# A change to a kernel

A Trainium2 kernel in Tile for eight cores. Each change is traced through the code before it is run; then its result is given, and at the end why.

## The inputs

From the reference program:

~~~python
D_MODEL = 2048
BATCH = 1
SEQ = 512
DEPTH = 1
N_BRANCH = 4
BRANCH_WIDTH = D_MODEL // 4
LRU_WIDTH = BRANCH_WIDTH
LRU_BLOCKS = 8
LRU_BLOCK_DIM = LRU_WIDTH // LRU_BLOCKS
LRU_CONV = 4
LRU_C = 8.0
POOL_WIDTH = BRANCH_WIDTH
POOL_WINDOWS = (2, 4, 8, 16)
POOL_GROUPS = 4
POOL_GROUP_DIM = POOL_WIDTH // POOL_GROUPS
SCONV_WIDTH = BRANCH_WIDTH
SCONV_K = 3
ATTN_HEADS = 8
HEAD_DIM = BRANCH_WIDTH // ATTN_HEADS
ATTN_WIDTH = ATTN_HEADS * HEAD_DIM
Q_BLOCK = 128
D_FF = 4 * D_MODEL
EPS = 1e-6
IN_SIZES = (LRU_WIDTH, POOL_WIDTH, 3 * SCONV_WIDTH, 3 * ATTN_WIDTH, ATTN_HEADS, N_BRANCH * D_MODEL)
N_IN = sum(IN_SIZES)
kernel_name = "hybrid_gated_parallel_mixers"
_drawn_inputs = setup_float32
def setup_float32(seed: int = 0) -> dict:
    key = jax.random.key(0)
    ks = jax.random.split(key, 24)
    L, D, W = DEPTH, D_MODEL, BRANCH_WIDTH
    nrm = lambda k, shape, fan: jax.random.normal(k, shape, jnp.float32) * (fan ** -0.5)
    u = jax.random.uniform(ks[9], (L, LRU_WIDTH), jnp.float32, 0.9, 0.999)
    a0 = u ** (1.0 / LRU_C)
    return {
        "x": jax.random.normal(ks[0], (BATCH, SEQ, D), jnp.float32),
        "norm_mix_g": 1.0 + 0.1 * jax.random.normal(ks[1], (L, D), jnp.float32),
        "w_in": nrm(ks[2], (L, D, N_IN), D),
        "lru_conv_w": nrm(ks[3], (L, LRU_CONV, LRU_WIDTH), LRU_CONV),
        "lru_conv_b": 0.02 * jax.random.normal(ks[4], (L, LRU_WIDTH), jnp.float32),
        "lru_wr": nrm(ks[5], (L, LRU_BLOCKS, LRU_BLOCK_DIM, LRU_BLOCK_DIM), LRU_BLOCK_DIM),
        "lru_br": 0.02 * jax.random.normal(ks[6], (L, LRU_WIDTH), jnp.float32),
        "lru_wi": nrm(ks[7], (L, LRU_BLOCKS, LRU_BLOCK_DIM, LRU_BLOCK_DIM), LRU_BLOCK_DIM),
        "lru_bi": 0.02 * jax.random.normal(ks[8], (L, LRU_WIDTH), jnp.float32),
        "lru_lambda": jnp.log(a0) - jnp.log1p(-a0),
        "pool_w": nrm(ks[10], (L, POOL_GROUPS, POOL_GROUP_DIM, POOL_GROUP_DIM), POOL_GROUP_DIM),
        "pool_scale": 1.0 + 0.1 * jax.random.normal(ks[11], (L, POOL_WIDTH), jnp.float32),
        "sconv_w": nrm(ks[12], (L, SCONV_K, SCONV_WIDTH), SCONV_K),
        "q_norm_g": 1.0 + 0.1 * jax.random.normal(ks[13], (L, HEAD_DIM), jnp.float32),
        "k_norm_g": 1.0 + 0.1 * jax.random.normal(ks[14], (L, HEAD_DIM), jnp.float32),
        "forget_b": jax.random.uniform(ks[15], (L, ATTN_HEADS), jnp.float32, 1.0, 5.0),
        "w_branch": nrm(ks[16], (L, N_BRANCH, W, D), W),
        "w_out": nrm(ks[17], (L, D, D), D),
        "norm_mlp_g": 1.0 + 0.1 * jax.random.normal(ks[18], (L, D), jnp.float32),
        "w_mlp_up": nrm(ks[19], (L, D, D_FF), D),
        "w_mlp_down": nrm(ks[20], (L, D_FF, D), D_FF),
    }
def setup_float32(seed=0):
    import zlib
    import numpy as np
    out = dict(_drawn_inputs(seed))
    spreads = {}
    factors = {'lru_br': 45.046, 'lru_bi': 31.647, 'q_norm_g': 4.929, 'k_norm_g': 5.051}
    for name, (base, spread) in spreads.items():
        noise = np.random.default_rng([zlib.crc32(name.encode()), seed]).standard_normal(out[name].shape)
        drawn = base * np.exp(spread * noise) if base else spread * noise
        out[name] = __import__('jax').numpy.asarray(drawn.astype(out[name].dtype))
    for name, factor in factors.items():
        out[name] = (out[name] * factor).astype(out[name].dtype)
    return out
def setup_inputs():
    return {k: jnp.asarray(v).astype(jnp.bfloat16) for k, v in setup_float32(0).items()}
~~~

## The kernel

This version passes the check below.

~~~python
import contextlib
import numpy as np
import ml_dtypes
from concourse import mybir
import concourse.bass as bass
BF = mybir.dt.bfloat16
F32 = mybir.dt.float32
AF = mybir.ActivationFunctionType
OP = mybir.AluOpType
AX = mybir.AxisListType
AXS = ("core_a", "core_b", "hbm")
GROUPS = [list(range(8))]
PAT = "R p f -> S p R f"
EPS = 1e-6
def input_shard_spec():
    return {
        "x": (None, None, AXS),
        "norm_mix_g": (None, AXS),
        "norm_mlp_g": (None, AXS),
        "lru_conv_w": (None, None, AXS),
        "lru_conv_b": (None, AXS),
        "lru_br": (None, AXS),
        "lru_bi": (None, AXS),
        "lru_lambda": (None, AXS),
        "lru_wr": (None, AXS, None, None),
        "lru_wi": (None, AXS, None, None),
        "sconv_w": (None, None, AXS),
        "forget_b": (None, AXS),
        "w_branch": (None, None, None, AXS),
        "w_out": (None, None, AXS),
        "w_mlp_up": (None, None, AXS),
        "w_mlp_down": (None, None, AXS),
    }
def _consts():
    p = np.arange(128)[:, None]
    j = np.arange(128)[None, :]
    ident = (p == j).astype(np.float32)
    one = np.ones((128, 2), np.float32)
    mask = np.where(j > p, -1e30, 0.0).astype(np.float32)
    halves = np.zeros((128, 2), np.float32)
    halves[0:64, 0] = 1.0
    halves[64:128, 1] = 1.0
    cst = np.concatenate([mask, halves, one], 1).astype(ml_dtypes.bfloat16)
    bands = []
    for w in (2, 4, 8, 16):
        inside = (j - p >= 0) & (j - p < w)
        d = inside / w - ident
        d0 = inside / np.minimum(j + 1, w) - ident
        prev = ((j + 128 - p) < w) / w
        bands.append(np.concatenate([d0, prev, 0 * d, 0 * d, d, prev], 1))
    band = np.concatenate(bands, 0).astype(ml_dtypes.bfloat16)
    return ident.astype(ml_dtypes.bfloat16), cst, band
def kernel(tc, ins, outs):
    nc = tc.nc
    V, A, T, S, G = nc.vector, nc.scalar, nc.tensor, nc.sync, nc.gpsimd
    out = outs[0]
    w_in = ins["w_in"]
    id_np, cst_np, band_np = _consts()
    id_d = nc.inline_tensor(id_np, name="id_np")
    cst_d = nc.inline_tensor(cst_np, name="cst_np")
    hot_d = nc.inline_tensor(np.eye(8, dtype=np.float32).astype(ml_dtypes.bfloat16), name="hot_np")
    band_d = nc.inline_tensor(band_np, name="band_np")
    pid = S.partition_id()
    st = contextlib.ExitStack()
    with st:
        st.enter_context(tc.manual_schedule())
        P = st.enter_context(tc.tile_pool(name="P", bufs=1, side="left"))
        PS = st.enter_context(tc.tile_pool(name="PS", bufs=1, space=bass.MemoryType.PSUM))
        e1 = contextlib.ExitStack()
        E1 = e1.enter_context(tc.tile_pool(name="E1", bufs=1, side="right"))
        e2 = contextlib.ExitStack()
        E2 = e2.enter_context(tc.tile_pool(name="E2", bufs=1, side="left"))
        def mm(name):
            return PS.tile([128, 512], F32, name=name, tag="mm", bufs=4)
        def sm(name):
            return PS.tile([128, 512], F32, name=name, tag="sm", bufs=3)
        def ring(name):
            return P.tile([128, 4096], BF, name=name, tag="w8", bufs=6)
        cst = P.tile([128, 132], BF, name="cst")
        idt = P.tile([128, 128], BF, name="idt")
        ident = idt[:, :]
        ones1 = cst[:, 130:131]
        maskt = cst[:, 0:128]
        halves = cst[:, 128:130]
        gmix = P.tile([128, 2], BF, name="gmix")
        gmixf = P.tile([128, 2], F32, name="gmixf")
        prm = P.tile([128, 16], BF, name="prm")
        pf = P.tile([128, 16], F32, name="pf")
        prm2 = P.tile([128, 4], BF, name="prm2")
        pf2 = P.tile([128, 4], F32, name="pf2")
        px = P.tile([128, 8], F32, name="px")
        xTo = P.tile([128, 2, 512], BF, name="xTo")
        st1 = P.tile([128, 4], F32, name="st1")
        st1a = P.tile([128, 8, 4], F32, name="st1a")
        rs1 = P.tile([128, 4], F32, name="rs1")
        st2 = P.tile([128, 4], F32, name="st2")
        st2a = P.tile([128, 8, 4], F32, name="st2a")
        rs2 = P.tile([128, 4], F32, name="rs2")
        brW = P.tile([128, 2, 8, 256], BF, name="brW")
        woW = P.tile([128, 16, 256], BF, name="woW")
        mg = P.tile([128, 2, 512], BF, name="mg")
        x1 = P.tile([128, 2, 512], BF, name="x1")
        x1g = P.tile([128, 2, 512], BF, name="x1g")
        x1a = P.tile([128, 2, 8, 512], BF, name="x1a")
        x1n = P.tile([128, 4, 256], BF, name="x1n")
        xTa = E1.tile([128, 2, 8, 512], BF, name="xTa")
        ya = E1.tile([128, 2, 8, 512], BF, name="ya")
        mga = E1.tile([128, 2, 8, 512], BF, name="mga")
        wgs = E1.tile([128, 4, 192], BF, name="wgs")
        psl = E1.tile([128, 4], BF, name="psl")
        pslf = E1.tile([128, 4], F32, name="pslf")
        fp = E1.tile([128, 32], F32, name="fp")
        fpa = E1.tile([128, 8, 32], F32, name="fpa")
        tg = E1.tile([128, 2, 4, 512], BF, name="tg")
        xn = E2.tile([128, 4, 256], BF, name="xn", tag="xn")
        xg = E2.tile([128, 2, 512], BF, name="xg", tag="xg")
        wz = E2.tile([128, 512], BF, name="wz")
        gWv = lambda t: t[:].rearrange("p (j r c) -> p j r c", j=2, r=8)
        gW = [gWv(ring("gW0"))]
        wA = ring("wA")[:].rearrange("p (i k c) -> p i k c", i=2, k=16)
        wB = ring("wB")[:].rearrange("p (i k c) -> p i k c", i=2, k=16)
        wT = [wB[:, 0], wA[:, 0], wA[:, 1]]
        wBx = wB[:, 1].rearrange("p k c -> p (k c)")
        wbp = wBx[:, 0:1024].rearrange("p (g c) -> p g c", g=4)
        wg = wBx[:, 1024:1536].rearrange("p (g c) -> p g c", g=4)
        gW += [gWv(ring(f"gW{b}")) for b in range(1, 4)]
        wV = E2.tile([128, 16, 128], BF, name="wV")
        band = E2.tile([128, 768], BF, name="band")
        wf = E2.tile([128, 2, 8], BF, name="wf")
        hot = E2.tile([128, 8], BF, name="hot")
        wrp = E2.tile([128, 128], BF, name="wrp")
        V.memset(prm[:], 0.0)
        V.memset(prm2[:], 0.0)
        V.memset(wz[:], 0.0)
        xv = ins["x"][0].rearrange("(t p) d -> p t d", p=128)
        S.dma_start(out=xn[:], in_=xv)
        A.dma_start(out=idt[:], in_=id_d[:, :])
        col = lambda ap: ap.rearrange("o c -> c o")
        A.dma_start(out=gmix[:], in_=ins["norm_mix_g"][0].rearrange("(j p) -> p j", p=128))
        def gcols(b, j):
            src = w_in[0, :, bass.ds(pid * 256 + (4104 + b * 2048), 256)].rearrange("(r j p) c -> p r j c", j=2, p=128)
            return src[:, :, j, :]
        def wcols(c0, n=64):
            return w_in[0, :, bass.ds(pid * 64 + c0, n)].rearrange("(k p) c -> p k c", p=128)
        S.dma_start(out=gW[0][:, 0], in_=gcols(0, 0))
        S.dma_start(out=wf[:], in_=w_in[0, bass.ds(pid * 256, 256), 4096:4104].rearrange("(j p) c -> p j c", p=128))
        c1 = contextlib.ExitStack()
        cc1 = c1.enter_context(tc.collective(
            replica_groups=GROUPS,
            shared_outs=[xTa[:], ya[:], st1a[:], fpa[:], mga[:], x1a[:]], sems=12))
        sem_i = [0]
        def send(cc, dst, src):
            i = sem_i[0]
            sem_i[0] += 1
            n = cc.remote_dma_broadcast_einops(dst, src, remote_sem=cc.sems[i], repeat=PAT)
            cc.wait_inc(cc.sems[i], n, acquire=[dst])
        G.memset(wrp[:], 0.0)
        scr = mm("scr0")
        def dummy(n):
            for _ in range(n):
                T.matmul(scr[:], wz[:, 0:128], wz[:], start=True, stop=True)
        dummy(5)
        V.tensor_copy(gmixf[:], gmix[:])
        tp = []
        for j in range(2):
            t_ = PS.tile([128, 512], BF, name=f"xtp{j}", tag="sm", bufs=3)
            tp.append(t_)
            for t in range(4):
                T.transpose(t_[:, t * 128:(t + 1) * 128], xn[:, t, j * 128:(j + 1) * 128], ident)
            hv = [slice(0, 256), slice(256, 512)]
            if j == 0:
                for h in hv:
                    V.tensor_scalar(xg[:, j, h], t_[:, h], gmixf[:, j:j + 1], None, OP.mult)
                    send(cc1, xTa[:, 0, :, h], xg[:, 0, h])
                V.memset(gW[0][0:1, 1, 0, 0:1], 0.0)
                V.memset(gW[0][0:1, 1, 4, 0:1], 0.0)
                sqj = E2.tile([128, 256], BF, name="sqj")
                for t in range(4):
                    A.activation(sqj[:], xn[:, t, :], AF.Square, accum_out=st1[:, t:t + 1])
                send(cc1, st1a[:], st1[:])
            else:
                for h in hv:
                    A.activation(xg[:, j, h], t_[:, h], AF.Copy, scale=gmixf[:, j:j + 1])
                    send(cc1, xTa[:, 1, :, h], xg[:, 1, h])
                A.copy(wT[1][0:1, 0, 0:1], gmixf[0:1, 0:1])
        dummy(4)
        psfp = sm("psfp")
        for t in range(4):
            for j in range(2):
                T.matmul(psfp[:, t * 8:t * 8 + 8], xg[:, j, t * 128:(t + 1) * 128], wf[:, j, :], start=j == 0, stop=j == 1)
        V.tensor_copy(fp[:], psfp[:, 0:32])
        send(cc1, fpa[:], fp[:])
        for j in range(2):
            V.tensor_copy(xTo[:, j, :], tp[j][:])
        for q in range(2):
            S.dma_start(out=gW[0][:, 1, q * 4:(q + 1) * 4], in_=gcols(0, 1)[:, q * 4:(q + 1) * 4])
        wA5 = wT[1].rearrange("p (r j) c -> p r j c", j=2)
        for j in range(2):
            for ci, c0 in enumerate((0, 1536)):
                src = w_in[0, :, bass.ds(pid * 64 + c0, 64)].rearrange("(r j p) c -> p r j c", j=2, p=128)
                S.dma_start(out=wA5[:, :, j, ci * 64:(ci + 1) * 64], in_=src[:, :, j, :])
        S.dma_start(out=wT[2][:, :, 0:64], in_=wcols(2048))
        S.dma_start(out=wT[2][:, :, 64:128], in_=wcols(1024))
        S.dma_start(out=wV[:, :, 0:64], in_=wcols(3584))
        S.dma_start(out=wV[:, :, 64:128], in_=wcols(512))
        S.dma_start(out=hot[:], in_=hot_d[bass.ds(pid, 1), :].to_broadcast([128, 8]))
        S.dma_start(out=cst[:], in_=cst_d[:, :])
        S.dma_start(out=wrp[0:64, 0:64], in_=ins["lru_wr"][0, 0])
        S.dma_start(out=wrp[0:64, 64:128], in_=ins["lru_wi"][0, 0])
        S.dma_start(out=wT[0][:, :, 0:64], in_=wcols(2560))
        S.dma_start(out=wT[0][:, :, 64:128], in_=wcols(3072))
        S.dma_start(out=band[:], in_=band_d[bass.ds((pid // 2) * 128, 128), :])
        G.dma_start(out=prm[:, 15:16], in_=ins["forget_b"][0:1, 0:1].to_broadcast([128, 1]))
        G.dma_start(out=prm[0:64, 11:12], in_=col(ins["lru_lambda"][0:1, :]))
        G.dma_start(out=prm[0:64, 4:8], in_=ins["lru_conv_w"][0].rearrange("k c -> c k"))
        G.dma_start(out=prm[64:128, 5:8], in_=ins["sconv_w"][0].rearrange("k c -> c k"))
        G.dma_start(out=prm[0:64, 8:9], in_=col(ins["lru_conv_b"][0:1, :]))
        G.dma_start(out=prm[0:64, 9:10], in_=col(ins["lru_br"][0:1, :]))
        G.dma_start(out=prm[64:128, 9:10], in_=col(ins["lru_bi"][0:1, :]))
        for b in range(1, 4):
            for j in range(2):
                S.dma_start(out=gW[b][:, j], in_=gcols(b, j))
        BL, BU = (0, 3), (2, 1)
        for p_ in range(2):
            S.dma_start(out=brW[0:64, p_], in_=ins["w_branch"][0, BL[p_]].rearrange("(r q) c -> q r c", q=64))
            if p_ == 0:
                S.dma_start(out=brW[64:128, p_], in_=ins["w_branch"][0, BU[p_]].rearrange("(r q) c -> q r c", q=64))
            else:
                S.dma_start(out=wg, in_=ins["pool_w"][0].rearrange("g i j -> i g j"))
                S.dma_start(out=wbp, in_=ins["w_branch"][0, 1].rearrange("(g p) c -> p g c", p=128))
        S.dma_start(out=woW[:], in_=ins["w_out"][0].rearrange("(k p) c -> p k c", p=128))
        KT = [(R, j) for j in range(2) for R in range(8)]
        def proj(i, name):
            ps = mm(name)
            for n, (R, j) in enumerate(KT):
                T.matmul(ps[:], wT[i][:, R * 2 + j, :], xTa[:, j, R, :], start=n == 0, stop=n == 15)
            return ps
        g0 = [[mm(f"g0{h}{c}") for c in range(2)] for h in range(2)]
        def gate0(j, h):
            for c, R in [(c, R) for q in range(0, 8, 4) for c in range(2) for R in range(q, q + 4)]:
                    T.matmul(g0[h][c][:, 0:256], gW[0][:, j, R, c * 128:(c + 1) * 128], xTa[:, j, R, h * 256:(h + 1) * 256],
                             start=j == 0 and R == 0, stop=j == 1 and R == 7)
        gate0(0, 0)
        gate0(0, 1)
        V.tensor_reduce(rs1[:], st1a[:].rearrange("p r t -> p t r"), AX.X, OP.add)
        V.tensor_scalar(rs1[:], rs1[:], 1.0 / 2048, EPS, OP.mult, OP.add)
        A.activation(rs1[:], rs1[:], AF.Sqrt)
        V.reciprocal(rs1[:], rs1[:])
        rb = E2.tile([128, 2, 4, 128], BF, name="rb")
        rhi = P.tile([128, 4], BF, name="rhi")
        rlo = P.tile([128, 4], BF, name="rlo")
        def spread(dst, hi, lo, src, n=4):
            V.tensor_copy(hi[:], src)
            V.tensor_tensor(lo[:], src, hi[:], OP.subtract)
            for h, s_ in enumerate((hi, lo)):
                V.tensor_copy(dst[:, h].rearrange("p a (b c) -> p (a b) c", b=n // 4),
                              s_[:].unsqueeze(2).to_broadcast([128, n, 512 // n]))
        def rows(ps, sp, parts=2):
            for t in range(4):
                for h in range(parts):
                    T.matmul(ps[:, t * 128:(t + 1) * 128], sp[:, h, t, :], ident, start=h == 0, stop=h == parts - 1)
        V.tensor_copy(rhi[:], rs1[:])
        V.tensor_copy(rb[:, 0], rhi[:].unsqueeze(2).to_broadcast([128, 4, 128]))
        vpad = E2.tile([128, 4, 128], BF, name="vpad")
        zpad = E2.tile([128, 4, 128], BF, name="zpad")
        kh = E2.tile([128, 512], BF, name="kh")
        CX = E2.tile([128, 516], BF, name="CX")
        pw = P.tile([128, 8], F32, name="pw")
        G.memset(vpad[:], 0.0)
        G.memset(zpad[:], 0.0)
        G.memset(wgs[:], 0.0)
        G.memset(kh[:], 0.0)
        qh = E2.tile([128, 512], BF, name="qh")
        G.memset(qh[64:128, :], 0.0)
        G.memset(qh[64:65, :], 1.0)
        G.memset(qh[96:97, :], 1.0)
        G.memset(CX[:], 0.0)
        V.memset(pw[:], -0.5)
        G.dma_start(out=prm2[0:64, 0:1], in_=col(ins["q_norm_g"][0:1, :]))
        G.dma_start(out=prm2[64:128, 0:1], in_=col(ins["k_norm_g"][0:1, :]))
        G.dma_start(out=prm2[:, 2:4], in_=ins["norm_mlp_g"][0].rearrange("(j p) -> p j", p=128))
        G.dma_start(out=psl[:], in_=ins["pool_scale"][0].rearrange("(g p) -> p g", p=128))
        gate0(1, 0)
        psr = sm("psr")
        rows(psr, rb, 1)
        rsb = E1.tile([128, 512], F32, name="rsb")
        A.copy(rsb[:], psr[:])
        gate0(1, 1)
        z0 = []
        for h in range(2):
            z = E1.tile([128, 512], F32, name=f"z0{h}", tag="zt", bufs=2)
            z0.append(z)
            for c in range(2):
                V.tensor_tensor(z[:, c * 256:(c + 1) * 256], g0[h][c][:, 0:256], rsb[:, h * 256:(h + 1) * 256], OP.mult)
        ps2 = proj(1, "psT2")
        gcx = E2.tile([128, 512], BF, name="gcx")
        xcx = E2.tile([128, 512], BF, name="xcx")
        gbx = E2.tile([128, 512], BF, name="gbx")
        up_ = slice(64, 128)
        lo = slice(0, 64)
        V.tensor_tensor(CX[lo, 3:515], ps2[lo, :], rsb[lo, :], OP.mult)
        V.tensor_tensor(gcx[up_, :], ps2[up_, :], rsb[up_, :], OP.mult)
        V.tensor_copy(pf[:], prm[:])
        V.tensor_scalar(px[:, 0:1], pf[:, 15:16], -1.0, None, OP.mult)
        A.activation(px[:, 1:2], pf[:, 11:12], AF.Softplus, scale=-1.0)
        V.tensor_scalar(px[:, 2:3], pf[:, 9:10], 0.5, None, OP.mult)
        V.tensor_scalar(px[:, 1:2], px[:, 1:2], -4.0, None, OP.mult)
        ps3 = proj(2, "psT3")
        V.tensor_tensor(xcx[up_, :], ps3[lo, :], rsb[lo, :], OP.mult)
        V.tensor_tensor(CX[up_, 3:515], gcx[up_, :], xcx[up_, :], OP.mult)
        V.tensor_tensor(gbx[up_, :], ps3[up_, :], rsb[up_, :], OP.mult)
        psv = mm("psV").rearrange("p (t c) -> p t c", t=4)
        for t in range(4):
            for n, (R, j) in enumerate(KT):
                T.matmul(psv[:, t, :], xTa[:, j, R, t * 128:(t + 1) * 128], wV[:, R * 2 + j, :],
                         start=n == 0, stop=n == 15)
        Pm = [E2.tile([128, (Q + 1) * 128], BF, name=f"Pm{Q}") for Q in range(4)]
        sst = E2.tile([128, 12], F32, name="sst")
        def att_s(Q):
            n = (Q + 1) * 128
            ps = (mm if Q == 3 else sm)(f"psS{Q}")
            d, qs = Q * 128, qh[:, Q * 128:n]
            T.matmul(ps[:, 0:n], qs, kh[:, 0:n], start=True, stop=True)
            V.tensor_tensor(ps[:, d:n], ps[:, d:n], maskt, OP.add)
            V.tensor_reduce(sst[:, Q:Q + 1], ps[:, 0:n], AX.X, OP.max, negate=True)
            A.activation(Pm[Q][:], ps[:, 0:n], AF.Exp, bias=sst[:, Q:Q + 1], accum_out=sst[:, 4 + Q:5 + Q])
        def att_n(Q):
            V.reciprocal(sst[:, 8 + Q:9 + Q], sst[:, 4 + Q:5 + Q])
            V.tensor_scalar(Pm[Q][:], Pm[Q][:], sst[:, 8 + Q:9 + Q], None, OP.mult)
        PTa = E2.tile([128, 4, 512], BF, name="PTa")
        def att_t(Q):
            n = (Q + 1) * 128
            pt = PS.tile([128, 512], BF, name=f"psPT{Q}", tag="sm", bufs=3)
            for K in range(Q + 1):
                T.transpose(pt[:, K * 128:(K + 1) * 128], Pm[Q][:, K * 128:(K + 1) * 128], ident)
            A.copy(PTa[:, 0:Q + 1, Q * 128:n], pt[:, 0:n].rearrange("p (k q) -> p k q", q=128))
        yy = PS.tile([128, 512], F32, name="yy", tag="yy", bufs=1)
        def att_v():
            for K in range(3, -1, -1):
                T.matmul(yy[:, K * 128:512], vpad[:, K, :], PTa[:, K, K * 128:512],
                         start=False, stop=K == 0, skip_group_check=K > 0)
        def fold():
            pt = PS.tile([128, 512], BF, name="pswg", tag="sm", bufs=3)
            for g in range(4):
                T.transpose(pt[:, g * 128:(g + 1) * 128], wg[:, g, :], ident)
            for g in range(4):
                A.activation(wgs[:, g, 64:192], pt[:, g * 128:(g + 1) * 128], AF.Copy, scale=pslf[:, g:g + 1])
        def fold2(g):
            pw_ = sm(f"psf{g}")
            for r in range(2):
                T.matmul(pw_[:, r * 256:(r + 1) * 256], wgs[:, g, r * 64:r * 64 + 128], wbp[:, g, :], start=True, stop=True)
            A.copy(brW[64:128, 1, 2 * g:2 * g + 2, :].rearrange("p r c -> p (r c)"), pw_[64:128, :])
        def pool_b():
            for s in range(4):
                n = (512, 256, 256, 128)[s]
                o = 0 if s == 0 else 512
                T.matmul(yy[:, s * 128:s * 128 + n], zpad[:, s, :], band[:, o:o + n],
                         start=s == 0, stop=False, skip_group_check=s > 0)
        ym = E2.tile([128, 2, 512], BF, name="ym", tag="xg")
        U = E2.tile([128, 512], F32, name="U")
        Ub = E2.tile([128, 512], BF, name="Ub")
        def conv(part):
            if part == 0:
                V.tensor_scalar(U[:], CX[:, 3:515], pf[:, 7:8], pf[:, 8:9], OP.mult, OP.add)
            for k in ((0,), (1, 2))[part]:
                V.scalar_tensor_tensor(U[:], CX[:, k:k + 512], pf[:, 4 + k:5 + k], U[:], OP.mult, OP.add)
            if part == 1:
                V.tensor_copy(Ub[:], U[:])
        L = lambda n: E2.tile([128, 512], F32, name=n)
        tr, aa, th, gi, a2 = L("tr"), L("aa"), L("th"), L("gi"), L("a2")
        def lru_g():
            pr = sm("psr_")
            T.matmul(pr[:], wrp[:], Ub[:], start=True, stop=True)
            A.activation(tr[:], pr[:], AF.Tanh, scale=0.5, bias=px[:, 2:3])
            A.activation(aa[lo, :], tr[lo, :], AF.Exp, scale=px[lo, 1:2], bias=px[lo, 1:2])
            A.activation(th[lo, :], tr[lo, :], AF.Tanh, scale=px[lo, 1:2], bias=px[lo, 1:2])
        def lru_m():
            V.scalar_tensor_tensor(th[lo, :], a2[lo, :], 1.0, th[lo, :], OP.add, OP.mult)
            A.activation(th[lo, :], th[lo, :], AF.Sqrt, scale=-0.25)
        def lru_s():
            V.tensor_tensor(gi[lo, :], gi[lo, :], th[lo, :], OP.mult)
            V.tensor_tensor_scan(ym[lo, 0, :], aa[lo, :], gi[lo, :], 0.0, OP.mult, OP.add)
            V.tensor_tensor(ym[up_, 0, :], U[up_, :], gbx[up_, :], OP.mult)
            send(cc1, ya[:, 0], ym[:, 0, :])
        def y1():
            A.copy(ym[:, 1, :], yy[:])
            send(cc1, ya[:, 1], ym[:, 1, :])
        gps = {}
        def gate(h, b, c, mid=None):
            if c == 0:
                gps[0] = mm(f"psg{h}{b}").rearrange("p (c t) -> p c t", c=2)
            ps = gps[0]
            for n, (R, j) in enumerate(KT):
                T.matmul(ps[:, c, :], gW[b][:, j, R, c * 128:(c + 1) * 128],
                         xTa[:, j, R, h * 256:(h + 1) * 256], start=n == 0, stop=n == 15)
                if n == 8 and mid is not None:
                    mid()
        zt = {}
        def gate_z(h, b):
            z = E1.tile([128, 2, 256], F32, name=f"zt{h}{b}", tag="zt", bufs=2)
            zt[0] = z
            V.tensor_tensor(z[:], gps[0], rsb[:, h * 256:(h + 1) * 256].unsqueeze(1).to_broadcast([128, 2, 256]), OP.mult)
            A.activation(tg[:, h, b, :], z[:].rearrange("p c t -> p (c t)"), AF.Tanh, scale=0.5)
        conv(0)
        fl = E2.tile([128, 4], F32, name="fl")
        fall = E2.tile([128, 32], F32, name="fall")
        V.tensor_reduce(fall[:], fpa[:].rearrange("p r f -> p f r"), AX.X, OP.add)
        nl = E2.tile([128, 4], F32, name="nl")
        V.tensor_tensor(fall[:].rearrange("p (t h) -> p t h", h=8), fall[:].rearrange("p (t h) -> p t h", h=8),
                        hot[:].unsqueeze(1).to_broadcast([128, 4, 8]), OP.mult)
        V.tensor_reduce(fl[:], fall[:].rearrange("p (t h) -> p t h", h=8), AX.X, OP.add)
        V.tensor_tensor(fl[:], fl[:], rs1[:], OP.mult)
        A.activation(nl[:], fl[:], AF.Softplus, scale=-1.0, bias=px[:, 0:1])
        for t in range(4):
            A.activation(vpad[:, t, 0:64], psv[:, t, 0:64], AF.Copy, scale=rs1[:, t:t + 1])
            A.activation(zpad[:, t, 64:128], psv[:, t, 64:128], AF.Copy, scale=rs1[:, t:t + 1])
        for h in range(2):
            A.activation(tg[:, h, 0, :], z0[h][:], AF.Tanh, scale=0.5)
        conv(1)
        nlb = E2.tile([128, 2, 4, 128], BF, name="nlb", tag="xn")
        nhi = P.tile([128, 4], BF, name="nhi")
        nlo = P.tile([128, 4], BF, name="nlo")
        spread(nlb, nhi, nlo, nl[:])
        ps1 = proj(0, "psT1")
        T1e = E2.tile([128, 512], BF, name="T1e")
        sqq = E2.tile([128, 512], BF, name="sqq")
        V.tensor_tensor(T1e[:], ps1[:], rsb[:], OP.mult)
        V.tensor_tensor(sqq[:], T1e[:], T1e[:], OP.mult)
        V.tensor_copy(pf2[:], prm2[:])
        V.tensor_copy(pslf[:], psl[:])
        V.tensor_copy(px[:, 4:5], pf2[:, 0:1])
        V.tensor_scalar(px[lo, 4:5], pf2[lo, 0:1], 0.125, None, OP.mult)
        cum = E2.tile([128, 512], F32, name="cum")
        r64, r96 = slice(64, 65), slice(96, 97)
        psc = sm("psc")
        rows(psc, nlb)
        psn = sm("psn")
        def norms():
            for t in range(4):
                T.matmul(psn[:, t * 2:t * 2 + 2], sqq[:, t * 128:(t + 1) * 128], halves, start=True, stop=True)
            lru_g()
        gate(0, 1, 0, norms)
        rqk = E2.tile([128, 8], F32, name="rqk")
        V.tensor_scalar(rqk[:], psn[:, 0:8], 1.0 / 64, EPS, OP.mult, OP.add)
        G.tensor_tensor(rqk[:], rqk[:], pw[:], OP.pow)
        rqb = rb
        qhi = P.tile([128, 8], BF, name="qhi")
        qlo = P.tile([128, 8], BF, name="qlo")
        V.tensor_tensor_scan(cum[r64, :], qh[r64, :], psc[r64, :], 0.0, OP.mult, OP.add)
        G.tensor_copy(kh[r64, :], cum[r64, :])
        G.tensor_tensor(kh[r96, :], cum[r64, :], kh[r64, :], OP.subtract)
        V.scalar_tensor_tensor(gi[lo, :], tr[up_, :], 1.0, U[lo, :], OP.add, OP.mult)
        V.tensor_tensor(a2[lo, :], aa[lo, :], aa[lo, :], OP.mult)
        spread(rqb, qhi, qlo, rqk[:], 8)
        lru_m()
        gate(0, 1, 1)
        gate_z(0, 1)
        psx = sm("psx")
        rows(psx, rqb)
        V.scalar_tensor_tensor(qh[lo, :], T1e[lo, :], px[lo, 4:5], psx[lo, :], OP.mult, OP.mult)
        V.scalar_tensor_tensor(kh[lo, :], T1e[up_, :], px[up_, 4:5], psx[up_, :], OP.mult, OP.mult)
        gate(0, 2, 0)
        fold()
        att_s(0)
        att_s(1)
        att_n(0)
        att_s(2)
        att_n(1)
        att_s(3)
        att_n(2)
        gate(0, 2, 1)
        att_n(3)
        pool_b()
        att_t(0)
        att_t(1)
        gate_z(0, 2)
        lru_s()
        gate(0, 3, 0)
        att_t(2)
        att_t(3)
        gate(0, 3, 1)
        gate_z(0, 3)
        att_v()
        y1()
        upW = [ring(f"upW{u}") for u in range(4)]
        for u in range(1, 4):
            if u < 3:
                A.copy(upW[u][0:1, 0:1], pf[0:1, 0:1])
        e2.close()
        M = st.enter_context(tc.tile_pool(name="M", bufs=1, side="left"))
        def load_up(u):
            S.dma_start(out=upW[u][:].rearrange("p (k c) -> p k c", c=256),
                        in_=ins["w_mlp_up"][0, :, u * 256:(u + 1) * 256].rearrange("(k p) c -> p k c", p=128))
        for u in range(3):
            load_up(u)
        W = P.tile([128, 2, 512], BF, name="Wp")
        def branch(h):
            m = []
            for p_ in range(2):
                pl = mm(f"pl{h}{p_}")
                pu = mm(f"pu{h}{p_}")
                for c in range(2):
                    for R in range(8):
                        T.matmul(pl[:, c * 256:(c + 1) * 256], brW[0:64, p_, R, c * 128:(c + 1) * 128],
                                 ya[0:64, p_, R, h * 256:(h + 1) * 256], start=R == 0, stop=R == 7)
                        T.matmul(pu[:, c * 256:(c + 1) * 256], brW[64:128, p_, R, c * 128:(c + 1) * 128],
                                 ya[64:128, p_, R, h * 256:(h + 1) * 256], start=R == 0, stop=R == 7)
                a, b = W[:, 0, :], W[:, 1, :]
                dst = mg[:, h, :]
                if p_ == 0:
                    V.scalar_tensor_tensor(dst, tg[:, h, BL[p_], :], 1.0, pl[:], OP.add, OP.mult)
                else:
                    V.scalar_tensor_tensor(b, tg[:, h, BL[p_], :], 1.0, pl[:], OP.add, OP.mult)
                    V.tensor_tensor(dst, dst, b, OP.add)
                V.scalar_tensor_tensor(a, tg[:, h, BU[p_], :], 1.0, pu[:], OP.add, OP.mult)
                V.tensor_tensor(dst, dst, a, OP.add)
            send(cc1, mga[:, h], mg[:, h, :])
        def wout(h):
            ps = mm(f"pw{h}").rearrange("p (c t) -> p c t", c=2)
            for ct in range(2):
                for n, (R, j) in enumerate(KT):
                    T.matmul(ps[:, ct, :], woW[:, R * 2 + j, ct * 128:(ct + 1) * 128],
                             mga[:, h, R, j * 256:(j + 1) * 256], start=n == 0, stop=n == 15)
            hs = slice(h * 256, (h + 1) * 256)
            V.scalar_tensor_tensor(x1[:, :, hs], ps, 0.5, xTo[:, :, hs], OP.mult, OP.add)
            for ct in range(2):
                V.tensor_scalar(x1g[:, h, ct * 256:(ct + 1) * 256], x1[:, ct, hs], pf2[:, 2 + ct:3 + ct], None, OP.mult)
            send(cc1, x1a[:, h], x1g[:, h, :])
        def wout_stat(h):
            for t in range(2):
                tt = h * 2 + t
                xp = PS.tile([128, 256], BF, name=f"xp{tt}", tag="sm", bufs=3)
                for ct in range(2):
                    T.transpose(xp[:, ct * 128:(ct + 1) * 128], x1[:, ct, tt * 128:(tt + 1) * 128], ident)
                A.activation(mg[:, 0, 0:256], xp[:], AF.Square, accum_out=st2[:, tt:tt + 1])
                A.copy(x1n[:, tt, :], xp[:])
        fold2(0)
        fold2(1)
        gate(1, 1, 0)
        fold2(2)
        fold2(3)
        gate(1, 1, 1)
        gate_z(1, 1)
        branch(0)
        gate(1, 2, 0)
        gate(1, 2, 1)
        gate_z(1, 2)
        gate(1, 3, 0)
        V.tensor_copy(upW[3][0:1, 0:1], pf[0:1, 0:1])
        wout(0)
        load_up(3)
        gate(1, 3, 1)
        gate_z(1, 3)
        branch(1)
        wout_stat(0)
        late = {}
        def up(h, u):
            ps = mm(f"pup{h}{u}").rearrange("p (c t) -> p c t", c=2)
            for i in range(2):
                f = u * 2 + i
                for n, (R, j) in enumerate(KT):
                    T.matmul(ps[:, i, :], upW[u][:, (R * 2 + j) * 256 + i * 128:(R * 2 + j) * 256 + (i + 1) * 128],
                             x1a[:, h, R, j * 256:(j + 1) * 256], start=n == 0, stop=n == 15)
            rl = P.tile([128, 512], BF, name=f"rl{h}{u}", tag="rl", bufs=2)
            A.activation(rl[:], ps.rearrange("p c t -> p (c t)"), AF.Relu)
            o = late["hown"][:, h, u // 2, (u % 2) * 512:(u % 2 + 1) * 512]
            V.tensor_tensor(o, rl[:], rl[:], OP.mult)
        hown = M.tile([128, 2, 2, 1024], BF, name="hown")
        oo = M.tile([128, 4, 256], BF, name="oo")
        late["hown"] = hown
        up(0, 0)
        up(0, 1)
        wout(1)
        c1.close()
        e1.close()
        LT = st.enter_context(tc.tile_pool(name="LT", bufs=1, side="right"))
        ha = LT.tile([128, 2, 2, 8, 1024], BF, name="ha")
        og = LT.tile([128, 4, 8, 256], BF, name="og")
        dW = [(ring if q < 2 else lambda n: LT.tile([128, 4096], BF, name=n))(f"dW{q}")[:].rearrange("p (k c) -> p k c", c=256)
              for q in range(4)]
        cc2 = st.enter_context(tc.collective(
            replica_groups=GROUPS, shared_outs=[ha[:], og[:], st2a[:]], sems=11, stream="late"))
        sem_i[0] = 0
        send(cc2, ha[:, 0, 0], hown[:, 0, 0, :])
        for q in range(4):
            S.dma_start(out=dW[q], in_=ins["w_mlp_down"][0, q * 2048:(q + 1) * 2048, :].rearrange("(k p) c -> p k c", p=128))
        up(0, 2)
        wout_stat(1)
        send(cc2, st2a[:], st2[:])
        up(0, 3)
        send(cc2, ha[:, 0, 1], hown[:, 0, 1, :])
        V.tensor_reduce(rs2[:], st2a[:].rearrange("p r t -> p t r"), AX.X, OP.add)
        V.tensor_scalar(rs2[:], rs2[:], 1.0 / 2048, EPS, OP.mult, OP.add)
        V.reciprocal(rs2[:], rs2[:])
        up(1, 0)
        up(1, 1)
        send(cc2, ha[:, 1, 0], hown[:, 1, 0, :])
        up(1, 2)
        up(1, 3)
        send(cc2, ha[:, 1, 1], hown[:, 1, 1, :])
        for t in range(4):
            h, tt = t // 2, t % 2
            ps = mm(f"pd{t}")
            held = None
            cuts = (0, 128, 192, 256) if t == 3 else (0, 256)
            for c in range(len(cuts) - 1):
                cs = slice(cuts[c], cuts[c + 1])
                pc = ps[:, cs] if c == 0 else mm(f"pd3{c}")[:, cs]
                n = 0
                for ch in range(2):
                    for R in range(8):
                        for i in range(4):
                            T.matmul(pc, ha[:, h, ch, R, i * 256 + tt * 128:i * 256 + (tt + 1) * 128],
                                     dW[R // 2][:, R % 2 * 8 + ch * 4 + i, cs], start=n == 0, stop=n == 63)
                            n += 1
                if t == 3:
                    fin = V.scalar_tensor_tensor(oo[:, t, cs], pc, rs2[:, t:t + 1], x1n[:, t, cs], OP.mult, OP.add)
                    send(cc2, og[:, t, :, cs], oo[:, t, cs])
                    if held is not None:
                        held_st = S.dma_start(out=held[0], in_=held[1])
                        tc.add_manual_dep(held_st.ins, fin.ins.name, mybir.DependencyInfo(
                            mybir.DependencyClass.Sync, mybir.DependencyReason.DATA), reason="behind the last exchange")
                        held = None
                    ov = out[0, t * 128:(t + 1) * 128, :].rearrange("p (r c) -> p r c", r=8)[:, :, cs]
                    if c == 1:
                        held = (ov, og[:, t, :, cs])
                    else:
                        S.dma_start(out=ov, in_=og[:, t, :, cs])
            if t == 3:
                continue
            V.scalar_tensor_tensor(oo[:, t, :], ps[:, 0:256], rs2[:, t:t + 1], x1n[:, t, :], OP.mult, OP.add)
            send(cc2, og[:, t], oo[:, t, :])
            S.dma_start(out=out[0, t * 128:(t + 1) * 128, :], in_=og[:, t].rearrange("p r c -> p (r c)"))
~~~

## The check

Each version is built for the chip and then run in the instruction-level simulator with its race detector on. The run must end, and the outputs must be finite and agree with the reference within bounds. A version can fail by a data race, a semaphore race, a deadlock, NaN or inf, wrong values, a read of memory that it has not written, or a refusal by the build. The simulator fills memory that was never written with NaN and refuses most reads of bytes that still belong to an earlier tile. Tile gives a tile its slot at its first write; tiles of one tag take their slots in the order in which the code first writes them, while other ready work may be reordered; a deadlock over slots is found when the kernel is built. The race detector takes semaphore waits and drains, with what follows from them, as order. Queue order serves between TensorE's matmuls and transposes, except in the row-tile case below; on another engine it does not order a compute instruction's write after an earlier compute instruction's read, whatever the distance. It also counts as data races, when nothing orders them, two engines on one PSUM bank and 32-partition quadrant, reads included; two matmuls from different row tiles of one tiling mode into one bank and quadrant; and two Pool instructions in which different Q7 cores both read or both write the same 16 partitions, the cores being counted from each operand's start partition. A wait on an engine's compute instruction covers its earlier compute instructions. Most reads of SBUF or PSUM bytes last written under another tensor's name are refused, padding included.

## Change 1, to the kernel above

~~~diff
--- before.py
+++ after.py
@@ -74,8 +74,10 @@
             return PS.tile([128, 512], F32, name=name, tag="mm", bufs=4)
         def sm(name):
             return PS.tile([128, 512], F32, name=name, tag="sm", bufs=3)
+        SLOT = {"gW0": 0, "wA": 1, "wB": 2, "gW1": 3, "gW2": 4, "gW3": 5,
+                "upW0": 0, "upW1": 1, "upW2": 2, "upW3": 3, "dW0": 4, "dW1": 5}
         def ring(name):
-            return P.tile([128, 4096], BF, name=name, tag="w8", bufs=6)
+            return P.tile([128, 4096], BF, name=name, tag=f"w8{SLOT[name]}", bufs=1)
         cst = P.tile([128, 132], BF, name="cst")
         idt = P.tile([128, 128], BF, name="idt")
         ident = idt[:, :]
@@ -375,6 +377,7 @@
             A.activation(aa[lo, :], tr[lo, :], AF.Exp, scale=px[lo, 1:2], bias=px[lo, 1:2])
             A.activation(th[lo, :], tr[lo, :], AF.Tanh, scale=px[lo, 1:2], bias=px[lo, 1:2])
         def lru_m():
+            V.tensor_tensor(a2[lo, :], aa[lo, :], aa[lo, :], OP.mult)
             V.scalar_tensor_tensor(th[lo, :], a2[lo, :], 1.0, th[lo, :], OP.add, OP.mult)
             A.activation(th[lo, :], th[lo, :], AF.Sqrt, scale=-0.25)
         def lru_s():
@@ -421,15 +424,15 @@
         nhi = P.tile([128, 4], BF, name="nhi")
         nlo = P.tile([128, 4], BF, name="nlo")
         spread(nlb, nhi, nlo, nl[:])
+        V.tensor_copy(pf2[:], prm2[:])
+        V.tensor_copy(pslf[:], psl[:])
+        V.tensor_copy(px[:, 4:5], pf2[:, 0:1])
+        V.tensor_scalar(px[lo, 4:5], pf2[lo, 0:1], 0.125, None, OP.mult)
         ps1 = proj(0, "psT1")
         T1e = E2.tile([128, 512], BF, name="T1e")
         sqq = E2.tile([128, 512], BF, name="sqq")
         V.tensor_tensor(T1e[:], ps1[:], rsb[:], OP.mult)
         V.tensor_tensor(sqq[:], T1e[:], T1e[:], OP.mult)
-        V.tensor_copy(pf2[:], prm2[:])
-        V.tensor_copy(pslf[:], psl[:])
-        V.tensor_copy(px[:, 4:5], pf2[:, 0:1])
-        V.tensor_scalar(px[lo, 4:5], pf2[lo, 0:1], 0.125, None, OP.mult)
         cum = E2.tile([128, 512], F32, name="cum")
         r64, r96 = slice(64, 65), slice(96, 97)
         psc = sm("psc")
@@ -450,17 +453,14 @@
         G.tensor_copy(kh[r64, :], cum[r64, :])
         G.tensor_tensor(kh[r96, :], cum[r64, :], kh[r64, :], OP.subtract)
         V.scalar_tensor_tensor(gi[lo, :], tr[up_, :], 1.0, U[lo, :], OP.add, OP.mult)
-        V.tensor_tensor(a2[lo, :], aa[lo, :], aa[lo, :], OP.mult)
         spread(rqb, qhi, qlo, rqk[:], 8)
-        lru_m()
         gate(0, 1, 1)
-        gate_z(0, 1)
         psx = sm("psx")
         rows(psx, rqb)
         V.scalar_tensor_tensor(qh[lo, :], T1e[lo, :], px[lo, 4:5], psx[lo, :], OP.mult, OP.mult)
         V.scalar_tensor_tensor(kh[lo, :], T1e[up_, :], px[up_, 4:5], psx[up_, :], OP.mult, OP.mult)
+        gate_z(0, 1)
         gate(0, 2, 0)
-        fold()
         att_s(0)
         att_s(1)
         att_n(0)
@@ -470,11 +470,13 @@
         att_n(2)
         gate(0, 2, 1)
         att_n(3)
+        lru_m()
+        fold()
         pool_b()
         att_t(0)
         att_t(1)
+        lru_s()
         gate_z(0, 2)
-        lru_s()
         gate(0, 3, 0)
         att_t(2)
         att_t(3)
~~~

### Trace

1. Hunks, in order.
 - `ring`: one tag "w8" with six bufs becomes six tags "w80".."w85" with bufs=1, fixed by `SLOT`. Each tile is 128 x 4096 bf16, 8 KiB a partition; six before, six after.
 - `lru_m` takes in the `a2` product.
 - The `pf2`, `pslf` and `px[:,4:5]` writes move above `proj(0)`.
 - The old `a2` line and the early `lru_m()` go; `gate_z(0, 1)` moves after the `qh`/`kh` writes.
 - `fold()` and `lru_m()` move after `att_n(3)`.
 - `lru_s()` moves ahead of `gate_z(0, 2)`.

2. Names in `SLOT`: gW0, wA, wB, gW1..gW3, upW0..upW3, dW0, dW1. dW2 and dW3 go to `LT.tile`, so no key is missing. New pairs: upW0 after gW0, upW1 after wA, upW2 after wB, upW3 after gW1, dW0 after gW2, dW1 after gW3.

3. Last accesses of the old tiles.
 - gW0: `gate0(1, 1)`, long past.
 - wA: `proj(1)` and `proj(2)`, past.
 - gW1: `gate(1, 1, 1)`, ahead of `V.tensor_copy(upW[3]...)`.
 - gW2: `gate(1, 2, 1)`; gW3: `gate(1, 3, 1)`; both ahead of dW0 and dW1.
 - wB: not only `proj(0)`. `wBx = wB[:, 1]` carries `wg`, read in `fold`, and `wbp`, read in `fold2(g)`. The last read is the `fold2(3)` matmul.

4. First writes of the new tiles: `A.copy(upW[1][0:1, 0:1], ...)`, then `A.copy(upW[2][0:1, 0:1], ...)` on ScalarE, then `load_up(0)` on the SP queue. All are written before the `fold2` calls. In the old version the first two took the two slots already free, gW0's and wA's, and only the third, upW0, had to wait for a later release, on the SP queue. There only loads stood behind it. Now upW2 is bound to wB's slot, so a ScalarE instruction carries that wait.

5. Question: can `fold2(3)` finish while ScalarE sits at `A.copy(upW[2])`? Each `fold2` takes `sm(f"psf{g}")`, tag "sm", bufs=3, and is evacuated by `A.copy(brW[64:128, 1, ...], pw_[64:128, :])`, also ScalarE and later in code.
 - g=0, 1, 2: the three sm slots are free once psPT1..psPT3 have been copied; those copies are ahead of the upW copies. The matmuls run.
 - g=3: psf3 needs psf0's slot, released by the `fold2(0)` copy. That copy is queued behind `A.copy(upW[2])`, which waits for the `fold2(3)` matmuls.
 The Trainium skill's PSUM page gives ScalarE a strict FIFO queue, so a later copy cannot pass the blocked one. The circle is: upW2 copy, wB release, fold2(3), psf0 release, fold2(0) copy, upW2 copy.

6. Could the scheduler put the upW2 copy later? `st.enter_context(tc.manual_schedule())` asks for the written order, though its body is not printed. If it may postpone unready work, the copy lands after `fold2(3)` and the circle opens; that would only delay `load_up(2)`. The tags no longer tie upW2 to the other upW tiles.

7. Remaining hunks. `pf2` reads `prm2`, whose three DMAs and memset are earlier; `pslf` reads `psl`, likewise. `fold` reads `pslf` later still. These close.

8. `lru_m`: `aa` and `th` come from `lru_g`, called in `norms`; `a2` is now written one line ahead of its reader on VectorE, and Tile tracks that dependency. `gi` is still written before `lru_s`. All operands lie on partitions 0-63 in SBUF.

9. `gate_z(0, 1)` uses `gps[0]` before `gate(0, 2, 0)` replaces it, and `gate_z(0, 2)` precedes `gate(0, 3, 0)`; the right banks are read. The sends keep their order: ya[:, 0] in `lru_s`, then ya[:, 1] in `y1`, so the semaphore indices hold.

10. `fold` after `att_n(3)`: pswg needs a sm slot after psS0..psS2. Those are released by the Exp activations, ahead on ScalarE. `wgs` was memset early and is read in `fold2`. No circle there.

11. Weighing: the moved arithmetic holds. The binding of upW2 to wB's slot puts a wait for `fold2(3)` in front of the ScalarE copies that `fold2(3)` needs. In written order that is a circle on every run, most likely met at the build. The forecast is a deadlock; the doubt left is whether the scheduler may postpone that copy.

Verdict before the run: it deadlocks (chance of passing: 8 in 100).

### Result

The version deadlocked.

~~~text
concourse.bass_interp.DeadlockException: Deadlock detected!
Tile upW2_780 (needed by I-783, InstTensorCopy from kernel.py::490) is waiting for a slot of tag 'w82' of pool 'P' (bufs=1); all of that tag's slots are held by wB_147.
Tile psf3_821 (needed by I-822, InstMatmult from kernel.py::353) is waiting for a slot of tag 'sm' of pool 'PS' (bufs=3); all of that tag's slots are held by psf0_792, psf1_796, psf2_817.
If the tiles on a line above must be live at the same time, raise bufs= for their tag or give some of them another tag.
Core 0, ins I-790, InstDMACopy from kernel.py::494 deadlocked waiting for instruction I-783, InstTensorCopy from kernel.py::490 to complete in instruction I-790
Core 0, ins I-795, InstTensorCopy from kernel.py::354 deadlocked waiting for instruction I-783, InstTensorCopy from kernel.py::490 to start in instruction I-795
Core 0, ins I-799, InstTensorCopy from kernel.py::354 deadlocked waiting for instruction I-795, InstTensorCopy from kernel.py::354 to start in instruction I-799
Core 0, ins I-820, InstTensorCopy from kernel.py::354 deadlocked waiting for instruction I-799, InstTensorCopy from kernel.py::354 to start in instruction I-820
Core 0, ins I-823, InstMatmult from kernel.py::353 deadlocked waiting for instruction I-822, InstMatmult from kernel.py::353 to start in instruction I-823
Core 0, ins I-824, InstTensorCopy from kernel.py::354 deadlocked waiting for instruction I-822, InstMatmult from kernel.py::353 to complete in instruction I-824
Core 0, ins I-824, InstTensorCopy from kernel.py::354 deadlocked waiting for instruction I-823, InstMatmult from kernel.py::353 to complete in instruction I-824
Core 0, ins I-825, InstMatmult from kernel.py::397 deadlocked waiting for instruction I-823, InstMatmult from kernel.py::353 to start in instruction I-825
Core 0, ins I-826, InstMatmult from kernel.py::397 deadlocked waiting for instruction I-825, InstMatmult from /op
~~~

## Trying a fix

Step 5 found this circle: upW2's copy I-783 waits on 'w82', held by wB; psf3 (I-822) waits on 'sm', held by psf0, psf1 and psf2, with copy I-795 behind I-783. The repair must give wB's slot to upW0, first written by an SP load.

~~~diff
--- before.py
+++ after.py
@@ -76,5 +76,5 @@
             return PS.tile([128, 512], F32, name=name, tag="sm", bufs=3)
         SLOT = {"gW0": 0, "wA": 1, "wB": 2, "gW1": 3, "gW2": 4, "gW3": 5,
-                "upW0": 0, "upW1": 1, "upW2": 2, "upW3": 3, "dW0": 4, "dW1": 5}
+                "upW1": 0, "upW2": 1, "upW0": 2, "upW3": 3, "dW0": 4, "dW1": 5}
         def ring(name):
             return P.tile([128, 4096], BF, name=name, tag=f"w8{SLOT[name]}", bufs=1)
~~~

The ScalarE copies into upW1 and upW2 now need only gW0 and wA, both long read, so the psf0 copy can run and fold2(3) can release wB. load_up(0) waits for that on SP, with only later loads behind it and nothing that fold2 needs. The count stays at six slots. The remaining risk is a race among the moved fold, lru_m and gate_z lines, hidden by the build's stop; their traced order shows none. Chance of passing: 88 in 100.

The patched version passed the check.

The run confirms that the build, simulator and race detector accept the patched version; it was not run on a chip. The patch cures the fault and keeps the change. Against the slots that change 1 chose, it gives up an early `load_up(0)` and `load_up(1)`: both now wait for `fold2(3)`, as `load_up(2)` had to there in any case. "Must" is too strong: upW2's first write and load could follow `fold2(3)`. "Only later loads behind it" is false: the SP stores to `out` follow too. No hunk was tested alone.

## Why change 1 failed

Two things decide. The text of the check says that a tile takes its slot at its first write, and the message shows the `fold2` copies waiting for the upW2 copy, written before them on ScalarE, to start. The PSUM page's strict FIFO agrees. In the kernel before the change, the shared tag "w8" with six bufs protected these lines: upW1 and upW2 took the slots that gW0 and wA had left, and upW0's wait fell on the SP queue.

On a chip. The build stops while the instructions are being ordered, so no program exists and nothing reaches a chip.

The trace in hindsight. The forecast of a deadlock was right, and steps 4 and 5 decided it. Step 5 holds, and so does what step 4 says of the first writes and of wB's slot. Its sentence "There only loads stood behind it" is false: the SP stores to `out` stood behind it too, after the loads. The circle does not turn on that.

Step 6 left open whether the scheduler may postpone the upW2 copy, since the body of `tc.manual_schedule()` is not printed. The result settles that for this copy: it was not postponed, and the later copies on ScalarE waited for it to start. Steps 7 to 10 closed the moved arithmetic, and the patched version passed with those moves unchanged. No second fault showed.

To carry over. When a shared ring tag is split into one tag per slot under `tc.manual_schedule()`, find for each new tile the last access of the old tile through all its views, and check that the new tile's first write does not stand, in its engine's written order, ahead of work which that access needs.
